# A change to a kernel

A Trainium2 kernel in raw Bass. Each change is traced through the code before it is run; then its result is given, and at the end why.

## The inputs

From the reference program:

~~~python
D_MODEL = 1024
BATCH = 1
SEQ = 512
DEPTH = 2
GRID_W = 64
CTX_LEN = 256
HEAD_DIM = 64
GROUP_W = D_MODEL // 4
N_HEADS = GROUP_W // HEAD_DIM
N_KV_HEADS = N_HEADS // 2
GQ = N_HEADS // N_KV_HEADS
KV_W = N_KV_HEADS * HEAD_DIM
IN_W = 5 * GROUP_W + 2 * (GROUP_W + 2 * KV_W)
SHORT_CONV = 3
CONF_CONV = 31
WINDOW = 128
Q_BLOCK = 128
N_EXPERTS = 16
EXPERT_FF = D_MODEL
CAPACITY_FACTOR = 2
ROPE_THETA = 10000.0
EPS = 1e-6
DEPTH_2 = 1
GDN_HEADS = 4
GDN_HEAD_DIM = 128
GDN_WIDTH = GDN_HEADS * GDN_HEAD_DIM
CONV_WIDTH = 4
CHUNK = 64
SWA_HEADS = 8
SWA_HEAD_DIM = 64
SWA_WIDTH = SWA_HEADS * SWA_HEAD_DIM
DILATED_CONFIGS = ((128, 1), (512, 4), (2048, 16))
BAND_BLOCK = 128
MIX_WIDTH = GDN_WIDTH + SWA_WIDTH
IN_SIZES = (3 * GDN_WIDTH, GDN_WIDTH, GDN_HEADS, GDN_HEADS, SWA_WIDTH, SWA_WIDTH, SWA_WIDTH)
IN_COLS = sum(IN_SIZES)
IN_SPLITS = tuple(int(c) for c in np.cumsum(IN_SIZES)[:-1])
D_FF = 2816
FFN_CONV_WIDTH = 3
RMS_EPS = 1e-6
L2_EPS = 1e-6
def setup_inputs(seed=0):
    out = dict(first_inputs(seed))
    for name, value in second_inputs(seed + 1).items():
        if name != "x":
            out[name + "_2"] = value
    return out
def setup_inputs(seed=0):
    import zlib
    import numpy as np
    out = dict(_drawn_inputs(seed))
    spreads = {}
    factors = {'ada_b': 2.932,
     'norm1_g': 6.313,
     'norm2_g': 6.537,
     'conv_b_b': 64.0,
     'conv_ln_g': 200.0,
     'conv_ln_b': 200.0,
     'sink': 8.0,
     'q_norm_g': 57.565,
     'k_norm_g': 179.969,
     'final_g': 4.461,
     'ln1_2': 3.564,
     'gdn_norm_2': 6.349,
     'ln2_2': 11.122,
     'ln_f_2': 21.485}
    for name, (base, spread) in spreads.items():
        noise = np.random.default_rng([zlib.crc32(name.encode()), seed]).standard_normal(out[name].shape)
        drawn = base * np.exp(spread * noise) if base else spread * noise
        out[name] = __import__('jax').numpy.asarray(drawn.astype(out[name].dtype))
    for name, factor in factors.items():
        out[name] = (out[name] * factor).astype(out[name].dtype)
    return out
~~~

## The kernel

This version passes the check below. Parts that the changes do not touch are left out, as marked.

~~~python
import numpy as np
import concourse.bass as bass
from concourse import mybir
from contextlib import ExitStack
F32 = mybir.dt.float32
F32R = mybir.dt.float32r
U32 = mybir.dt.uint32
ALU = mybir.AluOpType
ACT = mybir.ActivationFunctionType
AX = mybir.AxisListType
D = 1024
NRING = 3
# ... lines 13 to 15 left out
COLUMNS = (6, 7, 8, 9, 0, 1, 2, 3, 4, 5)
NEG = -1.0e30
EPS = 1e-6
# ... lines 19 to 22 left out
NVEC = V_FC + 66
# ... lines 24 to 27 left out
NCONST = C_TOK + 6
class Done:
    def __init__(self, sem):
        self.sem, self.n, self.at, self.sure = sem, 0, {}, False
# ... lines 32 to 54 left out
        k, before = self.slots[self.i % len(self.slots)], {}
# ... lines 56 to 68 left out
def weight_steps(ada_w, w_in, w_out, w_gate, w_up, w_down, w_in2, w_out2, w_gate2, w_up2, w_down2):
    loads, steps = [], []
# ... lines 71 to 89 left out
    def ada(l, units):
        for u in units:
            add(ada_w[l, :, u * 512:(u + 1) * 512], 8, 512, "raw")
    ada(0, range(4))
    for l in range(2):
# ... lines 95 to 102 left out
        for half in (0, 512):
# ... lines 104 to 114 left out
        if l == 1:
            for ld in loads[first + 1:wide]:
# ... lines 117 to 122 stand in the diff
    add(w_in2[:, 1536:2048], 8, 512, "k")
# ... lines 124 to 127 left out
    for half in (0, 512):
# ... lines 129 to 133 left out
        for half in (0, 512):
            add(w_down2[r0:r1, half:half + 512], (r1 - r0) // 128, 512, "k")
    for ld in loads[second:]:
        ld["slots"] = (0, 1, 2, 3)
    turn, slots, last, count = -1, (), {}, {}
    q, last_q, nq, wide, split = -1, {}, 0, None, None
    for ld in loads:
# ... lines 141 to 143 left out
        ld.update(slot=k, n=count[k], before=last.get(k), after=split if k > 3 else None)
        last[k] = ld
        for st in ld["steps"]:
# ... lines 147 to 149 left out
            q = (q + 1) % NQ
# ... lines 151 to 156 stand in the diff
        while done < len(steps) and done <= used + LOOK:
            if not steps[done]["raw"] and steps[done]["after"] is not None and used <= steps[done]["after"]:
# ... lines 159 to 164 left out
    T = 6
# ... lines 166 to 191 left out
        for what, after in (("mean", "centre"), ("var", "variance")):
# ... lines 193 to 232 left out
    for _ in later:
# ... lines 234 to 245 left out
    T = 6 if need_ctx else 4
    plan, late, work = [], [], []
    picked, routed, sent, done, given, spreads = set(), set(), [], {}, set(), set()
# ... lines 249 to 349 left out
def program(nc, vecs, rows, frow, heads, consts, hconst, bias, x, ctxt, ada_w, w_in, w_out, router,
            w_gate, w_up, w_down, w_in2, w_out2, w_gate2, w_up2, w_down2, out):
    with ExitStack() as es:
        def sb(name, *shape):
            return es.enter_context(nc.sbuf_tensor(name, list(shape), F32))
        def sem(name):
            return es.enter_context(nc.semaphore(name))
        VEC = sb("VEC", 128, NVEC)
        ROW = sb("ROW", 128, NROW)
        CON = sb("CON", 128, NCONST)
        RT_W = sb("ROUTER", 128, 2, 8, 32)
        X = sb("X", 128, 6, D)
# ... lines 362 to 365 left out
        MODS2 = sb("MODS", 128, 2, 48, 2)
        MSC2 = sb("MSC", 128, 2, 2, 8, 2)
        SCT = sb("SCT", 128, 8, 2)
        SM = sb("SM", 128, 512)
        IDX = es.enter_context(nc.sbuf_tensor("IDX", [128, 4], U32))
        SLOT = es.enter_context(nc.sbuf_tensor("SLOT", [64, 64], U32))
        HROWS = nc.dram_tensor("hrows", (768, D), F32, kind="Internal").ap()
        XROWS = nc.dram_tensor("xrows", (768, D), F32, kind="Internal").ap()
        S32 = sb("S32", 128, 8, 32)
        SEL = SM[:, 400:416]
# ... lines 376 to 381 left out
        VECY, TM0, TM1 = sb("VECY", 128, 1024)[:, :], sb("TM0", 128, 512)[:, :], sb("TM1", 128, 512)[:, :]
        PS = es.enter_context(nc.psum_tensor("PS", [128, 4096], F32))
# ... lines 384 to 396 stand in the diff
            return shaped(RF, off, dims)
# ... lines 398 to 401 left out
        loads, steps, ahead = weight_steps(ada_w, w_in, w_out, w_gate, w_up, w_down, w_in2, w_out2, w_gate2,
                                           w_up2, w_down2)
# ... lines 404 to 416 left out
        def held(*key):
            k = where.get(key, (0,))
# ... lines 419 to 424 stand in the diff
        QKT = [rf(6144, 3, 768), rf(8448, 3, 768)]
        T1, T2, RTB = ar(6144, 384), ar(6528, 384), [ar(6912, 384), ar(7296, 384)]
# ... lines 427 to 440 left out
        HE = [ar(11200, 512), ar(11712, 512), ar(12224, 512)]
# ... lines 442 to 448 left out
        def streams(l):
            return ((0, 0, 4), (1, 4, 2))
# ... lines 451 to 460 left out
        UP = [rf(4608, 512), rf(5120, 512)]
        CT, CU = [rf(5632, 512), rf(6144, 512)], [rf(6656, 512), rf(7168, 512)]
# ... lines 463 to 476 stand in the diff
        EB2, ET2, SB2 = [rf(2048, 512), rf(2560, 512)], [rf(3072, 512), rf(3584, 512)], [rf(4096, 512), rf(4608, 512)]
        BIAS = [ar(14336, 512), ar(14848, 512)]
# ... lines 479 to 487 left out
        YAT = rf(4096, 4, 512)
        YH2, YL2 = asp(0, 8, 512), asp(4096, 8, 512)
        HN3 = ar(11264, 4, 1024)
# ... lines 491 to 494 left out
        def ffn_plan():
            for part, (r0, r1) in enumerate(FFN):
                for c0 in range(r0, r1, 512):
                    nt = min(4, (r1 - c0) // 128)
# ... lines 499 to 504 stand in the diff
                    for st in ld["before"]["steps"]:
                        if st["raw"]:
                            e.wait_ge(pe, P["w", st["i"]])
                        elif st["pool"]:
                            e.wait_ge(pool, G["lo", st["i"]])
                        else:
                            e.wait_ge(dve, V["lo", st["i"]])
# ... lines 512 to 517 stand in the diff
            def bank(ring, key, *free):
                k, before = ring.take(*free)
                for s, n in before:
                    e.wait_ge(s, n)
                where[key] = k
                return held(*key)
# ... lines 524 to 534 left out
            def turned(o, width, parts, *names):
                for i, a in enumerate(parts):
                    n = a.shape[0]
                    ins = e.transpose(o[0:a.shape[1], width * i:width * i + n], a, CON[0:n, C_ID:C_ID + n])
                ins.then_inc(pe, P(*names))
            def ada(ring, l, u, q):
                if q == 3:
                    o = bank(ring, ("adat", l, u), (V, ("mods", l, u)))
                    e.wait_ge(act, A["adarow", l, u])
                    for c in range(4):
                        ins = e.matmul(o[:, 2 * c:2 * c + 2], ROW4[:, 128 * c:128 * c + 128], SEL[:, 0:2], start=True, stop=True)
                    ins.then_inc(pe, P(("adat", l, u)))
                    return
                if q == 0:
                    bank(ring, ("ada", l, u), (A, ("adarow", l, u)))
                o = held("ada", l, u)
                st, w, _ = weights()
# ... lines 552 to 563 stand in the diff
                    st, h, lo = weights()
                    for s, t0, n in parts:
# ... lines 566 to 574 stand in the diff
# ... lines 575 to 681 left out
            def mix_out(l, need_ctx):
                nt = 6 if need_ctx else 4
                src = [YT[:, j, :] for j in range(4)] + [YT2[:, j, :] for j in range(4)]
                for half in range(2):
                    for _ in range(2):
                        st, w, _ = weights()
                        for t in range(nt):
# ... lines 689 to 700 left out
                            elif names:
# ... lines 702 to 713 stand in the diff
                    for s, t0, n in streams(l)[:2 if need_ctx else 1]:
                        e.wait_ge(act, A["h2T", l, j0 + 2, s])
                        e.wait_ge(dve, V["h2T", l, j0 + 3, s])
# ... lines 717 to 740 left out
            def experts(l, need_ctx):
# ... lines 742 to 744 left out
                    def tokens(ins=None):
                        for i in range(4):
                            j, r = st["k0"] + i, 64 * (i % 2)
                            ins = e.matmul(a[r:r + 64, :], xs[:, j, 0:64], w[:, i, :], start=j < 2, stop=j > 5)
                        return ins
# ... lines 750 to 758 left out
                for what, *k in plans[l][1]:
# ... lines 760 to 827 left out
                    elif what == "send":
# ... lines 829 to 831 left out
                        if t == half == 0:
                            e.wait_ge(act, A["route", l, g, 0])
# ... lines 834 to 847 stand in the diff
                    ins.then_inc(pe, P(("w", st["i"]), name[1]))
            def tokens(name, on, k, hi, lo_):
                for n in range(0, k, 2):
                    st, h, lo = weights()
                    for t in range(4):
                        if n == 0:
                            bank(every, (*name, t), (on, (*name, t)))
                        o, z = held(*name, t), tiles4[t]
                        for i in range(2):
                            j = n + i
                            e.matmul(o, hi[:, j, z], h[:, i, :], start=j == 0, stop=False)
                            e.matmul(o, hi[:, j, z], lo[:, i, :], start=False, stop=False)
                            ins = e.matmul(o, lo_[:, j, z], h[:, i, :], start=False, stop=j == k - 1)
                        names = [(*name, t)] if n == k - 2 else []
                        if t == 3:
# ... lines 863 to 873 stand in the diff
# ... lines 874 to 901 left out
            def delta_rule():
# ... lines 903 to 961 left out
                for t, z in enumerate(tiles4):
# ... lines 963 to 986 left out
# ... lines 987 to 997 stand in the diff
                project(l, need_ctx)
                attend(l, need_ctx)
# ... lines 1000 to 1008 stand in the diff
                o = bank(every, ("bg", i), (A, ("beta",)) if i == 0 else (V, ("graw",)))
# ... lines 1010 to 1019 left out
# ... lines 1020 to 1028 stand in the diff
                    e.wait_ge(dve, V["gl", FFN[part][1] // 128 - 1])
                    for half in range(2):
                        tokens(("down2", part, half), V, nf, GH, GL)
        def scalar(e):
            todo = iter(ahead)
            def weights():
                for st in next(todo):
# ... lines 1036 to 1045 left out
                    e.activation(h, load_buffer(ld)[:, js, cs], ACT.Copy).then_inc(act, A(("hi", st["i"])))
            def ada(l, u, q):
                if q < 2:
                    weights()
                elif q == 2:
                    e.wait_ge(pe, P["adaq", l, u, 1])
# ... lines 1052 to 1076 stand in the diff
                    weights()
# ... lines 1078 to 1176 left out
            def mix_out(l):
                for _ in range(4):
# ... lines 1179 to 1189 stand in the diff
                e.wait_ge(pe, P["parts", l, 0])
# ... lines 1191 to 1273 left out
            def tokens(name, k, dst=None):
                for n in range(0, k, 2):
                    weights()
                if dst is not None:
                    for t in range(4):
                        e.wait_ge(pe, P[(*name, t)])
                        e.activation(dst[:, t, :], held(*name, t), ACT.Copy).then_inc(act, A((*name, t)))
            def columns(names, fin):
                for name in names:
                    weights()
                    fin(name)
# ... lines 1285 to 1329 left out
            def delta_rule():
# ... lines 1331 to 1364 left out
                for t in range(4):
# ... lines 1366 to 1374 left out
                    e.activation(os_, held("o", t), ACT.Square).then_inc(act, A(("osq", t)))
                    e.wait_ge(dve, V["oms", t])
                    e.activation(SM[:, 212:216], SM[:, 212:216], ACT.Sqrt).then_inc(act, A(("orms", t)))
                    e.activation(Z[:, t, :], Z[:, t, :], ACT.Silu).then_inc(act, A(("zsilu", t)))
# ... lines 1379 to 1425 stand in the diff
            weights()
            e.wait_ge(pe, P["bg", 0])
            e.activation(BR, held("bg", 0)[0:4, :], ACT.Sigmoid).then_inc(act, A(("beta",)))
# ... lines 1429 to 1440 left out
            for j in (4, 5, 6, 7, 0, 1, 2, 3):
# ... lines 1442 to 1446 left out
                    e.wait_ge(act, A["yaT", 3])
# ... lines 1448 to 1457 stand in the diff
                for n, (f, _) in enumerate(pairs):
                    weights()
                    g_ = GS[(slot + n) % 6]
                    e.wait_ge(dve, V["gate", f])
                    e.activation(g_, g_, ACT.Silu).then_inc(act, A(("gsilu", f)))
                for n, (f, fl) in enumerate(pairs):
                    weights()
                    e.wait_ge(dve, V["gu", f])
                    if part and f == FFN[1][0] // 128:
                        e.wait_ge(pe, P["down2", 0, 1, 3])
                    e.activation(GH[:, fl, :], GS[(slot + n) % 6], ACT.Copy).then_inc(act, A(("gh", f)))
                slot += len(pairs)
                if pairs[-1][0] == FFN[part][1] // 128 - 1:
# ... lines 1471 to 1481 stand in the diff
                for st in next(todo):
# ... lines 1483 to 1489 left out
            def ada(l, u, q):
                if q < 2:
                    weights()
                    return
                if q < 4:
                    return
                qv = V_L + l * V_LN + V_ADA + 4 * u
                m_ = MODS2[:, l, 4 * u:4 * u + 4, :]
                e.wait_ge(pe, P["adat", l, u])
                b4 = held("adat", l, u)[:, 0:8].rearrange("p (c s) -> p c s", s=2)
                e.tensor_tensor(m_, b4, VEC[:, qv:qv + 4].unsqueeze(2).to_broadcast([128, 4, 2]), ALU.add
                                ).then_inc(dve, V(("mods", l, u)))
                for i, (s, n) in enumerate(((1, V_N1), (4, V_N2))):
                    if u == 2 * s + 1:
                        g = VEC[:, V_L + l * V_LN + n:V_L + l * V_LN + n + 8].unsqueeze(2).to_broadcast([128, 8, 2])
# ... lines 1505 to 1531 stand in the diff
                vb = V_L + l * V_LN
# ... lines 1533 to 1754 left out
            def mix_out(l, need_ctx):
# ... lines 1756 to 1758 left out
                for half in range(2):
                    z = slice(512 * half, 512 * half + 512)
                    for t in range(nt):
                        s = 0 if t < 4 else 1
                        e.wait_ge(pe, P["mix", l, half, t])
                        e.wait_ge(act, A["spread", l, 2, s, 1])
                        if half * nt + t > 3:
                            n = half * nt + t - 4
# ... lines 1767 to 1776 stand in the diff
                                        ).then_inc(dve, V(("h2T", l, j, s)))
# ... lines 1778 to 1822 left out
            def experts(l, need_ctx):
# ... lines 1824 to 1827 left out
                for what, *k in plans[l][1]:
# ... lines 1829 to 1927 left out
                    elif what == "send":
# ... lines 1929 to 1931 left out
                        if g:
# ... lines 1933 to 1939 stand in the diff
                    for t in range(4):
# ... lines 1941 to 1946 stand in the diff
# ... lines 1947 to 1985 left out
            def delta_rule():
# ... lines 1987 to 2039 left out
                for t in range(4):
# ... lines 2041 to 2061 left out
                    e.tensor_tensor(o3, held("o", t).rearrange("p (h d) -> p h d", d=128),
                                    r4.unsqueeze(2).to_broadcast([128, 4, 128]), ALU.mult).then_inc(dve, V(("onorm", t)))
# ... lines 2064 to 2066 left out
                    e.wait_ge(act, A["zsilu", t])
# ... lines 2068 to 2100 stand in the diff
                convolve(C[:, f, :], ("qkvc", f), 4, lambda j: VEC[:, V_CQ + 12 * j + f:V_CQ + 12 * j + f + 1])
# ... lines 2102 to 2104 left out
            e.tensor_scalar(GR, held("bg", 1)[0:4, :], SM[0:4, 501:502], None, ALU.add).then_inc(dve, V(("graw",)))
# ... lines 2106 to 2121 left out
            for j in (4, 5, 6, 7, 0, 1, 2, 3):
                src = YBT[:, j - 4, :] if j >= 4 else YAT[:, j, :]
# ... lines 2124 to 2131 stand in the diff
                for n, (f, _) in enumerate(pairs):
                    weights()
                    g_ = GS[(slot + n) % 6]
                    e.wait_ge(pe, P["gate", f])
                    e.wait_ge(dve, V.n)
                    convolve(g_, ("gate", f), 3, lambda j: VEC[:, V_FC + 22 * j + f:V_FC + 22 * j + f + 1])
                for n, (f, fl) in enumerate(pairs):
# ... lines 2139 to 2144 left out
                    e.tensor_tensor(GL[:, fl, :], g_, GH[:, fl, :].bitcast(F32), ALU.subtract).then_inc(dve, V(("gl", f)))
                slot += len(pairs)
# ... lines 2147 to 2158 stand in the diff
                for _ in range(n):
# ... lines 2160 to 2283 left out
    bias = np.zeros((8, 128, 512), f)
# ... lines 2285 to 2304 left out
    rows = [g["gdn_norm_2"][0], g["sink"][0], g["sink"][1]]
    for l in range(2):
        rows += [g["q_norm_g"][l]] * 4 + [g["k_norm_g"][l]] * 2
    con, hc, bias = tables()
# ... lines 2309 to 2328 left out
~~~

## The check

Each version is built for the chip and then run in the instruction-level simulator with its race detector on. The run must end, and the outputs must be finite and agree with the reference within bounds. A version can fail by a data race, a semaphore race, a deadlock, NaN or inf, wrong values, a read of memory that it has not written, or a refusal by the build. The simulator fills memory that was never written with NaN and refuses most reads of bytes that still belong to an earlier tile.

## Change 1, to the kernel above

~~~diff
--- before.py
+++ after.py
@@ -117,6 +117,7 @@
                 ld["slots"] = (0, 1, 2, 3)
         for ld in loads[wide:]:
             ld["slots"] = (4, 5, 6, 0, 1, 2) + (3,) * l
+            ld["expert"] = True
     second = len(loads)
     for c0 in (0, 512, 1024):
         add(w_in2[:, c0:c0 + 512], 8, 512, "f")
@@ -151,6 +152,8 @@
             st.update(q=q, after=wide, before=last_q.get(q), pool=nq % 2 == 1)
             split, last_q[q] = st["i"], st
             nq += 1
+    next(ld for ld in loads if "expert" in ld and ld["before"] and "expert" in ld["before"])["rows"] = True
+    next(ld for ld in loads if ld["slot"] == NRING)["sums"] = True
     ahead, done = [], 0
     for used in range(len(steps)):
         now = []
@@ -384,13 +387,14 @@
         IDN, ONE = CON[:, C_ID:C_ID + 128], CON[:, C_ONE:C_ONE + 128]
         IOT = CON[:, C_IOTA:C_IOTA + 64]
         pe, act, dve, pool = sem("pe_done"), sem("act_done"), sem("dve_done"), sem("pool_done")
-        consts_in, tokens_in, stored = sem("consts_in"), sem("tokens_in"), sem("stored")
+        vectors_in, masks_in, consts_in, stored = (sem(n) for n in ("vectors_in", "masks_in", "consts_in", "stored"))
+        tokens_in = [sem("x_in"), sem("ctx_in")]
         rows_out, gathered = sem("rows_out"), sem("gathered")
         sums_out, added, sums_in = sem("sums_out"), sem("added"), [sem(f"sums_in{t}") for t in range(6)]
         rows_in, mask_in, bias_in = sem("rows_in"), sem("mask_in"), [sem(f"bias_in{i}") for i in range(2)]
         weights_in = [sem(f"weights_in{i}") for i in range(NRING + 4)]
         P, A, V, G = Done(pe), Done(act), Done(dve), Done(pool)
-        N_CONSTS = 16 * 6
+        N_CONSTS = 16 * 4
         def ar(off, *dims):
             return shaped(AR, off, dims)
         def rf(off, *dims):
@@ -419,6 +423,7 @@
             return PS[:, 512 * k[0]:512 * k[-1] + 512]
         HTH, HTL = rr(0, 8, 768), rr(6144, 8, 768)
         HN = QKV = ar(0, 6, 1024)
+        HF = [VECY[:, 0:512], VECY[:, 512:1024]]
         AB, CH, UB, SG = ar(6144, 2, 768), ar(7680, 2, 768), ar(9216, 2, 768), ar(10752, 2, 768)
         YT, YT2 = ar(12288, 4, 768), rf(0, 4, 768)
         EB, ETB = [rf(3072, 768), rf(3840, 768), VECY[:, 0:768]], [rf(o, 768) for o in (4608, 5376, 10752, 11520)]
@@ -463,14 +468,14 @@
         DN = [rf(7680, 512), rf(8192, 512)]
         CD, CE = [rf(8704, 512), rf(9216, 512)], [rf(9728, 512), rf(10240, 512)]
         HTH2, HTL2 = rr(0, 8, 512), rr(4096, 8, 512)
-        HN2 = ar(0, 4, 1024)
+        XG, HN2, JUNK = ar(0, 4, 1024), ar(4096, 4, 1024), [ar(8192, 1024), ar(9216, 1024)]
         KTOK, VTOK = ar(0, 4, 4, 128), ar(2048, 4, 4, 128)
         C = ar(4096, 12, 512)
         Z = ar(10240, 4, 512)
         VB = ar(12288, 4, 512)
         QB, KB = rf(8192, 4, 512), rf(10240, 4, 512)
         HROW = ar(14336, 1024)[0:4, :]
-        FG = ar(12288, 1024)
+        FG = VECY
         BR, GR = VECY[0:4, 0:512], VECY[0:4, 512:1024]
         AZ = TM0[0:4, :]
         YBT = rf(0, 4, 512)
@@ -499,6 +504,17 @@
                     yield part, r0, [(c0 // 128 + c, (c0 - r0) // 128 + c) for c in range(nt)]
         def sync(e):
             for ld in loads:
+                if "rows" in ld:
+                    for t in range(6):
+                        e.wait_ge(pool, G["x", 0, 1, t])
+                        e.dma_start(XROWS[128 * t:128 * t + 128, :], X[:, t, :]).then_inc(sums_out, 16)
+                    for t in range(6):
+                        e.wait_ge(dve, V["hn", "0b", t])
+                        e.dma_start(HROWS[128 * t:128 * t + 128, :], HN[:, t, :]).then_inc(rows_out, 16)
+                if "sums" in ld:
+                    for t in range(6):
+                        e.wait_ge(added, 32 * 16)
+                        e.dma_start(X[:, t, :], XROWS[128 * t:128 * t + 128, :]).then_inc(sums_in[t], 16)
                 if ld["after"] is not None:
                     e.wait_ge(pe, P["w", ld["after"]])
                 if ld["before"] is not None:
@@ -512,6 +528,10 @@
                 elif ld["slot"] == NRING:
                     e.wait_ge(dve, V["hn", "1a", 5])
                 e.dma_start(load_buffer(ld), ld["src"]).then_inc(weights_in[ld["slot"]], 16)
+            for t in range(4):
+                e.wait_ge(dve, V["out", t])
+                e.dma_start(out[128 * t:128 * t + 128, :], HN3[:, t, :]).then_inc(stored, 16)
+            e.wait_ge(stored, 64)
         def tensor(e):
             todo, freed = iter(steps), {}
             every = Ring([(i,) for i in range(8)], freed)
@@ -552,12 +572,23 @@
                 for i in range(4):
                     ins = e.matmul(o[32 * i:32 * i + 32, :], S32[:, st["k0"] + i, :], w[:, i, :], start=q == 0, stop=q == 1)
                 ins.then_inc(pe, P(("w", st["i"]), ("adaq", l, u, q)))
+            def turn_tiles(hn, key, name, free):
+                for j in range(8):
+                    bank(every, name(j), free(j))
+                for t in range(4):
+                    e.wait_ge(dve, V["hn", key, t])
+                    for j in range(8):
+                        ins = e.transpose(held(*name(j))[:, 128 * t:128 * t + 128], hn[:, t, 128 * j:128 * j + 128], IDN)
+                        if t == 3:
+                            ins.then_inc(pe, P(name(j)))
+            def turn_context(key, name, free):
+                for j in range(8):
+                    o = bank(every, name(j), free(j))
+                    e.wait_ge(dve, V["hn", key, 5])
+                    turned(o, 128, [HN[:, 4 + i, 128 * j:128 * j + 128] for i in range(2)], name(j))
             def turn_hidden(l):
-                for j in range(8):
-                    for s, t0, n in streams(l):
-                        o = bank(every, ("hT", l, j, s), (V, ("hT", l, j, s)))
-                        e.wait_ge(dve, V["hn", f"{l}a", t0 + n - 1])
-                        turned(o, 128, [HN[:, t0 + i, 128 * j:128 * j + 128] for i in range(n)], ("hT", l, j, s))
+                turn_tiles(HN, f"{l}a", lambda j: ("hT", l, j, 0), lambda j: (A, ("hT", l, j, 0)))
+                turn_context(f"{l}a", lambda j: ("hT", l, j, 1), lambda j: (A, ("hT", l, j, 1)))
             def project(l, need_ctx):
                 parts = [(0, 0, 512)] + ([(1, 512, 256)] if need_ctx else [])
                 for f in COLUMNS:
@@ -566,9 +597,11 @@
                         on, name = (V, ("pf", l, f, s)) if f in (4, 5) else (A, ("pf", l, f, s))
                         o = bank(every, ("pf", l, f, s), (on, name))[:, 0:n]
                         z = slice(t0, t0 + n)
-                        if f == COLUMNS[0]:
-                            e.wait_ge(dve, V["hT", l, 7, 1])
                         for j in range(8):
+                            if f == COLUMNS[0]:
+                                e.wait_ge(dve, V["hT", l, j, s])
+                            if f == COLUMNS[-1]:
+                                e.wait_ge(dve, V["hT", l, j, 1])
                             e.matmul(o, h[:, j, :], HTH[:, j, z], start=j == 0, stop=False)
                             e.matmul(o, h[:, j, :], HTL[:, j, z], start=False, stop=False)
                             ins = e.matmul(o, lo[:, j, :], HTH[:, j, z], start=False, stop=j == 7)
@@ -702,12 +735,9 @@
                                 ins.then_inc(pe, P(*names))
             def route(l, need_ctx):
                 T = 6 if need_ctx else 4
-                for j in range(8):
-                    for s, t0, n in streams(l)[:2 if need_ctx else 1]:
-                        on = (V if j % 2 else A, ("h2T", l, j, s))
-                        o = bank(every, ("h2T", l, j, s), on)
-                        e.wait_ge(dve, V["hn", f"{l}b", t0 + n - 1])
-                        turned(o, 128, [HN[:, t0 + i, 128 * j:128 * j + 128] for i in range(n)], ("h2T", l, j, s))
+                turn_tiles(HN, f"{l}b", lambda j: ("h2T", l, j, 0), lambda j: (V if j % 2 else A, ("h2T", l, j, 0)))
+                if need_ctx:
+                    turn_context(f"{l}b", lambda j: ("h2T", l, j, 1), lambda j: (V if j % 2 else A, ("h2T", l, j, 1)))
                 for s, t0, n in streams(l)[:2 if need_ctx else 1]:
                     bank(every, ("parts", l, s), (V if s else A, ("parts", l, s)))
                 for j0 in (0, 4):
@@ -834,14 +864,13 @@
                             e.wait_ge(dve, V["y", l, 2 * g + 1])
                         e.matmul(o, st_[:, 128 * t:128 * t + 128], yb[:, z], start=True, stop=True).then_inc(
                             pe, P(("send", l, g, t, half)))
-            def columns(names, *before):
+            def columns(names, fresh=None):
                 for c, name in enumerate(names):
                     st, h, lo = weights()
                     o = bank(every, name[1], (name[0], name[1]))
-                    if c == 0:
-                        for s, n in before:
-                            e.wait_ge(s, n)
                     for j in range(8):
+                        if c == 0 and fresh is not None:
+                            e.wait_ge(dve, V[fresh, j])
                         e.matmul(o, h[:, j, :], HTH2[:, j, :], start=j == 0, stop=False)
                         e.matmul(o, h[:, j, :], HTL2[:, j, :], start=False, stop=False)
                         ins = e.matmul(o, lo[:, j, :], HTH2[:, j, :], start=False, stop=j == 7)
@@ -863,11 +892,6 @@
                             ins.then_inc(pe, P(("w", st["i"]), *names))
                         elif names:
                             ins.then_inc(pe, P(*names))
-            def turn_hidden2(hn, name, key):
-                for j in range(8):
-                    o = bank(every, (name, j), (V, (name, j)))
-                    e.wait_ge(dve, V["hn", key, 3])
-                    turned(o, 128, [hn[:, i, 128 * j:128 * j + 128] for i in range(4)], (name, j))
             def second_attention():
                 n_items = len(heads2)
                 for i in range(n_items + 3):
@@ -987,11 +1011,16 @@
                     o = bank(every, ("yaT", t), (A, ("yaT", t)))
                     e.wait_ge(dve, V["gated", t])
                     turned(o, 128, [OS[t % 2][:, hz] for hz in tiles4], ("yaT", t))
-            e.wait_ge(consts_in, N_CONSTS)
             e.wait_ge(dve, V["s4"])
             for u in range(4):
-                for q in (0, 1, 3):
+                for q in range(2):
                     ada(every, 0, u, q)
+                if u == 0:
+                    e.wait_ge(dve, V["sel"])
+                else:
+                    ada(every, 0, u - 1, 3)
+            ada(every, 0, 3, 3)
+            e.wait_ge(consts_in, N_CONSTS)
             for l in range(2):
                 need_ctx = l == 0
                 turn_hidden(l)
@@ -1000,9 +1029,8 @@
                 mix_out(l, need_ctx)
                 route(l, need_ctx)
                 experts(l, need_ctx)
-            turn_hidden2(HN2, "xT", "2b")
-            ready = (dve, V["xT", 7])
-            columns([(V, ("qkvc", f)) for f in range(12)], ready)
+            turn_tiles(HN2, "2b", lambda j: ("xT", j), lambda j: (V, ("xT", j)))
+            columns([(V, ("qkvc", f)) for f in range(12)], "xT")
             tokens(("z",), A, 8, HTH2, HTL2)
             st, h, lo = weights()
             for i in range(2):
@@ -1020,9 +1048,9 @@
             e.wait_ge(dve, V["y2", 3])
             for half in range(2):
                 tokens(("mix2", half), V, 8, YH2, YL2)
-            turn_hidden2(HN3, "x3T", "2c")
+            turn_tiles(HN3, "2c", lambda j: ("x3T", j), lambda j: (V, ("x3T", j)))
             for part, r0, pairs in ffn_plan():
-                columns([(V, ("gate", f)) for f, _ in pairs], (dve, V["x3T", 7]))
+                columns([(V, ("gate", f)) for f, _ in pairs], "x3T")
                 columns([(V, ("gu", f)) for f, _ in pairs])
                 if pairs[-1][0] == FFN[part][1] // 128 - 1:
                     nf = (FFN[part][1] - r0) // 128
@@ -1052,25 +1080,29 @@
                     if u or l:
                         e.wait_ge(pe, P["adat", *((l, u - 1) if u else (0, 11))])
                     e.activation(ROW4, held("ada", l, u), ACT.Copy).then_inc(act, A(("adarow", l, u)))
-            def normalise(dst, key, tiles, *before, arrive=None):
-                for s, n in before:
-                    e.wait_ge(s, n)
-                for t in tiles:
-                    if arrive is not None:
-                        e.wait_ge(arrive[t], 16)
-                    e.activation(dst[:, t, :], X[:, t, :], ACT.Square, accum_out=SM[:, t:t + 1]
-                                 ).then_inc(act, A(("ss", key, t)))
-                rs = SM[:, 6:6 + len(tiles)]
-                e.wait_ge(dve, V["ms", key])
-                e.activation(rs, rs, ACT.Sqrt).then_inc(act, A(("rms", key)))
+            def square(dst, key, t, src, c):
+                e.activation(dst, src[:, t, :], ACT.Square, accum_out=SM[:, c + t:c + t + 1]).then_inc(act, A(("ss", key, t)))
+            def root(key, t, c):
+                e.wait_ge(dve, V["ms", key, t])
+                e.activation(SM[:, c + t:c + t + 1], SM[:, c + t:c + t + 1], ACT.Sqrt).then_inc(act, A(("rms", key, t)))
+            def normalise(dst, key, ready):
+                for t, (sm, n) in enumerate(ready):
+                    e.wait_ge(sm, n)
+                    square(dst[:, t, :], key, t, X, 0)
+                    if t:
+                        root(key, t - 1, 6)
+                root(key, len(ready) - 1, 6)
             def split_hidden(l):
-                for j in range(8):
-                    for s, t0, n in streams(l):
-                        z = slice(128 * t0, 128 * (t0 + n))
+                for s, t0, n in streams(l):
+                    z = slice(128 * t0, 128 * (t0 + n))
+                    for j in range(8):
                         e.wait_ge(pe, P["hT", l, j, s])
-                        e.activation(HTH[:, j, z], held("hT", l, j, s)[:, 0:128 * n], ACT.Identity,
-                                     bias=MODS2[:, l, j, s:s + 1], scale=MSC2[:, l, 0, j, s:s + 1]
-                                     ).then_inc(act, A(("hT", l, j, s)))
+                        if j > 1 or s:
+                            e.wait_ge(dve, V["hT", l, j - 2, s] if j > 1 else V["hT", l, j + 6, 0])
+                        for o in (HF[j % 2][:, 0:128 * n], HTH[:, j, z]):
+                            ins = e.activation(o, held("hT", l, j, s)[:, 0:128 * n], ACT.Identity,
+                                               bias=MODS2[:, l, j, s:s + 1], scale=MSC2[:, l, 0, j, s:s + 1])
+                            ins.then_inc(act, A(*([] if o.dtype == F32 else [("hT", l, j, s)])))
             def project(l, need_ctx):
                 parts = [(0, 0, 512)] + ([(1, 512, 256)] if need_ctx else [])
                 for f in COLUMNS:
@@ -1179,11 +1211,9 @@
                     weights()
             def route(l, need_ctx):
                 T = 6 if need_ctx else 4
-                for j in range(0, 8, 2):
-                    for s, t0, n in streams(l)[:2 if need_ctx else 1]:
+                for s, t0, n in streams(l)[:2 if need_ctx else 1]:
+                    for j in range(0, 8, 2):
                         e.wait_ge(pe, P["h2T", l, j, s])
-                        if j == s == 0:
-                            e.wait_ge(pe, P["mix", l, 1, T - 1])
                         e.activation(HT[:, j, 128 * t0:128 * (t0 + n)], held("h2T", l, j, s)[:, 0:128 * n], ACT.Identity,
                                      bias=MODS2[:, l, 24 + j, s:s + 1], scale=MSC2[:, l, 1, j, s:s + 1]
                                      ).then_inc(act, A(("h2T", l, j, s)))
@@ -1379,47 +1409,50 @@
                     e.wait_ge(pe, P["yaT", t])
                     e.activation(YAT[:, :, z], held("yaT", t).rearrange("p (a b) -> p a b", b=128), ACT.Copy
                                  ).then_inc(act, A(("yaT", t)))
-            e.dma_start(VEC[:, :], vecs).then_inc(consts_in, 16)
-            e.dma_start(CON[:, :], consts).then_inc(consts_in, 16)
+            e.dma_start(VEC[:, :], vecs).then_inc(vectors_in, 16)
+            e.dma_start(CON[:, :], consts).then_inc(masks_in, 16)
+            e.dma_start(X[:, 0:4, :], x.rearrange("(t p) d -> p t d", p=128)).then_inc(tokens_in[0], 16)
+            e.dma_start(X[:, 4:6, :], ctxt.rearrange("(t p) d -> p t d", p=128)).then_inc(tokens_in[1], 16)
+            e.wait_ge(vectors_in, 16)
+            e.activation(SCT[:, :, :], VEC[:, 0:16].rearrange("p (a j) -> p j a", a=2), ACT.Sigmoid
+                         ).then_inc(act, A(("sct",)))
             e.dma_start(ROW[:, :], rows.to_broadcast([128, NROW])).then_inc(consts_in, 16)
             for l in range(2):
                 e.dma_start(RT_W[:, l, :, :], router[l].rearrange("(j p) e -> p j e", p=128)).then_inc(consts_in, 16)
             e.dma_start(SM[0:4, 500:502], heads).then_inc(consts_in, 16)
-            e.dma_start(X[:, 0:4, :], x.rearrange("(t p) d -> p t d", p=128)).then_inc(tokens_in, 16)
-            e.dma_start(X[:, 4:6, :], ctxt.rearrange("(t p) d -> p t d", p=128)).then_inc(tokens_in, 16)
+            for q in range(3):
+                ada(0, 0, q)
+            normalise(HN, "0a", [(tokens_in[0], 16)] * 4 + [(tokens_in[1], 16)] * 2)
+            for u in range(1, 4):
+                for q in (2, 0, 1):
+                    ada(0, u, q)
             e.wait_ge(consts_in, N_CONSTS)
-            e.activation(SCT[:, :, :], VEC[:, 0:16].rearrange("p (a j) -> p j a", a=2), ACT.Sigmoid
-                         ).then_inc(act, A(("sct",)))
-            for u in range(4):
-                for q in range(3):
-                    ada(0, u, q)
             for l in range(2):
                 need_ctx = l == 0
                 T = 6 if need_ctx else 4
-                if l == 0:
-                    normalise(HN, "0a", range(6), (tokens_in, 32))
-                else:
-                    normalise(HN, "1a", range(6), (pe, P["pick", 0, 7, 7]), arrive=sums_in)
+                if l:
+                    e.wait_ge(pe, P["pick", 0, 7, 7])
+                    normalise(HN, "1a", [(sums_in[t], 16) for t in range(6)])
                 split_hidden(l)
                 project(l, need_ctx)
                 attend(l, need_ctx)
                 mix_out(l)
-                normalise(HN, f"{l}b", range(T), (pool, G["x", l, 1, T - 1]), (pe, P["mix", l, 1, T - 1]))
-                for t in range(0 if l else T):
-                    e.dma_start(XROWS[128 * t:128 * t + 128, :], X[:, t, :]).then_inc(sums_out, 16)
-                for t in range(0 if l else T):
-                    e.wait_ge(dve, V["hn", f"{l}b", t])
-                    e.dma_start(HROWS[128 * t:128 * t + 128, :], HN[:, t, :]).then_inc(rows_out, 16)
+                normalise(HN, f"{l}b", [(pool, G["x", l, 1, t]) for t in range(T)])
                 route(l, need_ctx)
+                if l:
+                    e.wait_ge(pe, P["logits", 1])
+                    e.dma_start(FG, frow[0:1, :].to_broadcast([128, D])).then_inc(rows_in, 16)
                 experts(l, need_ctx)
-                for t in range(0 if l else T):
-                    e.wait_ge(added, 32 * 16)
-                    e.dma_start(X[:, t, :], XROWS[128 * t:128 * t + 128, :]).then_inc(sums_in[t], 16)
-            e.wait_ge(dve, V["sent", 1, 7, 3, 1])
-            e.dma_start(FG, frow[0:1, :].to_broadcast([128, D])).then_inc(rows_in, 16)
+            for t in range(4):
+                e.wait_ge(dve, V["sent", 1, 7, t, 1])
+                square(JUNK[0], "2a", t, X, 0)
+                e.wait_ge(dve, V["xg", t])
+                square(JUNK[1], "2b", t, XG, 16)
+                root("2a", t, 6)
+                if t:
+                    root("2b", t - 1, 20)
+            root("2b", 3, 20)
             e.dma_start(HROW, hconst).then_inc(mask_in, 16)
-            normalise(HN2, "2a", range(4))
-            normalise(HN2, "2b", range(4), (dve, V["xg", 3]))
             split2(HTH2, "xT", V_LN1)
             columns([("qkvc", f) for f in range(12)], silu_conv)
             tokens(("z",), 8, Z)
@@ -1448,10 +1481,8 @@
                 e.activation(YH2[:, j, :], src, ACT.Copy).then_inc(act, A(("y2", j)))
             for half in range(2):
                 tokens(("mix2", half), 8)
-            e.wait_ge(dve, V["mix2", 1, 3])
-            e.wait_ge(pe, P["mix2", 1, 3])
+            normalise(HN3, "2c", [(dve, V["mix2", 1, t]) for t in range(4)])
             e.dma_start(VECY, frow[1:2, :].to_broadcast([128, D])).then_inc(rows_in, 16)
-            normalise(HN3, "2c", range(4))
             split2(HTH2, "x3T", V_LN2)
             slot = 0
             for part, r0, pairs in ffn_plan():
@@ -1471,11 +1502,7 @@
                     nf = (FFN[part][1] - r0) // 128
                     for half in range(2):
                         tokens(("down2", part, half), nf)
-            normalise(HN3, "2d", range(4), (dve, V["down2", 1, 1, 3]), (pe, P["down2", 1, 1, 3]))
-            for t in range(4):
-                e.wait_ge(dve, V["out", t])
-                e.dma_start(out[128 * t:128 * t + 128, :], HN3[:, t, :]).then_inc(stored, 16)
-            e.wait_ge(stored, 64)
+            normalise(HN3, "2d", [(dve, V["down2", 1, 1, t]) for t in range(4)])
         def vector(e):
             todo = iter(ahead)
             def weights():
@@ -1505,27 +1532,39 @@
                         e.wait_ge(dve, V.n)
                         e.scalar_tensor_tensor(MSC2[:, l, i, :, :], MODS2[:, l, 8 * s:8 * s + 8, :], 1.0, g, ALU.add,
                                                ALU.mult).then_inc(dve, V(("msc", l, i)))
-            def normalise(dst, key, tiles):
-                n = len(tiles)
-                rs = SM[:, 6:6 + n]
-                e.wait_ge(act, A["ss", key, n - 1])
-                e.tensor_scalar(rs, SM[:, 0:n], 1.0 / D, EPS, ALU.mult, ALU.add).then_inc(dve, V(("ms", key)))
-                e.wait_ge(act, A["rms", key])
+            def mean_square(key, t, c=0):
+                e.wait_ge(act, A["ss", key, t])
+                e.tensor_scalar(SM[:, 6 + t:7 + t], SM[:, t:t + 1], 1.0 / D, EPS, ALU.mult, ALU.add).then_inc(dve, V(("ms", key, t)))
+            def scaled(dst, key, t, gain=None):
+                rs = SM[:, 6 + t:7 + t]
+                e.wait_ge(act, A["rms", key, t])
                 e.reciprocal(rs, rs).then_inc(dve, V())
                 e.wait_ge(dve, V.n)
-                for t in tiles:
-                    e.tensor_scalar(dst[:, t, :], X[:, t, :], rs[:, t:t + 1], None, ALU.mult
-                                    ).then_inc(dve, V(("hn", key, t)))
+                if gain is None:
+                    e.tensor_scalar(dst[:, t, :], X[:, t, :], rs, None, ALU.mult).then_inc(dve, V(("hn", key, t)))
+                else:
+                    e.scalar_tensor_tensor(dst[:, t, :], X[:, t, :], rs, gain, ALU.mult, ALU.mult).then_inc(dve, V(("out", t)))
+            def behind(dst, key, t, last, gain=None):
+                if t:
+                    mean_square(key, t - 1)
+                if t > 1:
+                    scaled(dst, key, t - 2, gain)
+                if t == last:
+                    scaled(dst, key, last - 1, gain)
+                    mean_square(key, last)
+                    scaled(dst, key, last, gain)
+            def normalise(dst, key, n):
+                for t in range(n):
+                    mean_square(key, t)
+                    if t:
+                        scaled(dst, key, t - 1)
+                scaled(dst, key, n - 1)
             def split_hidden(l):
-                for j in range(8):
-                    for s, t0, n in streams(l):
-                        z, tmp = slice(128 * t0, 128 * (t0 + n)), TM0[:, 0:128 * n]
+                for s, t0, n in streams(l):
+                    z = slice(128 * t0, 128 * (t0 + n))
+                    for j in range(8):
                         e.wait_ge(act, A["hT", l, j, s])
-                        e.wait_ge(dve, V.n)
-                        e.tensor_scalar(tmp, held("hT", l, j, s)[:, 0:128 * n], MSC2[:, l, 0, j, s:s + 1],
-                                        MODS2[:, l, j, s:s + 1], ALU.mult, ALU.add).then_inc(dve, V())
-                        e.wait_ge(dve, V.n)
-                        e.tensor_tensor(HTL[:, j, z], tmp, HTH[:, j, z].bitcast(F32), ALU.subtract
+                        e.tensor_tensor(HTL[:, j, z], HF[j % 2][:, 0:128 * n], HTH[:, j, z].bitcast(F32), ALU.subtract
                                         ).then_inc(dve, V(("hT", l, j, s)))
             def project(l, need_ctx):
                 parts = [(0, 0, 512)] + ([(1, 512, 256)] if need_ctx else [])
@@ -1767,10 +1806,12 @@
                             e.wait_ge(pool, G["x", l, n // nt, n % nt])
                         e.tensor_tensor(TMPB[(half * nt + t) % 4], held("mix", l, half, t), GATE1[s][:, z], ALU.mult
                                         ).then_inc(dve, V(("mix", l, half, t)))
+                        if half:
+                            behind(HN, f"{l}b", t, nt - 1)
             def route(l, need_ctx):
                 T = 6 if need_ctx else 4
-                for j in range(1, 8, 2):
-                    for s, t0, n in streams(l)[:2 if need_ctx else 1]:
+                for s, t0, n in streams(l)[:2 if need_ctx else 1]:
+                    for j in range(1, 8, 2):
                         e.wait_ge(pe, P["h2T", l, j, s])
                         e.tensor_scalar(HT[:, j, 128 * t0:128 * (t0 + n)], held("h2T", l, j, s)[:, 0:128 * n],
                                         MSC2[:, l, 1, j, s:s + 1], MODS2[:, l, 24 + j, s:s + 1], ALU.mult, ALU.add
@@ -1933,7 +1974,7 @@
                             e.wait_ge(dve, V["sent", l, g - 1, t, half])
                         e.tensor_tensor(X[:, t, z], held("send", l, g, t, half), X[:, t, z], ALU.add
                                         ).then_inc(dve, V(("sent", l, g, t, half)))
-            def tokens(name, k, residual=False):
+            def tokens(name, k, residual=False, key=None, gain=None):
                 for n in range(0, k, 2):
                     weights()
                 if residual:
@@ -1941,6 +1982,10 @@
                         z = slice(512 * name[-1], 512 * name[-1] + 512)
                         e.wait_ge(pe, P[(*name, t)])
                         e.tensor_tensor(X[:, t, z], held(*name, t), X[:, t, z], ALU.add).then_inc(dve, V((*name, t)))
+                        if key and name[-1]:
+                            if gain is not None and t == 2:
+                                e.wait_ge(rows_in, 32)
+                            behind(HN3, key, t, 3, gain)
             def convolve(o, name, taps, vcol, *finish):
                 b = held(*name)
                 e.tensor_scalar(o, b, vcol(taps - 1), None, ALU.mult).then_inc(dve, V())
@@ -2068,33 +2113,57 @@
                     e.wait_ge(dve, V.n)
                     e.tensor_tensor(os_, os_, Z[:, t, :], ALU.mult).then_inc(dve, V(("gated", t)))
             e.memset(S32[:, :, :], 0.0).then_inc(dve, V())
-            e.wait_ge(consts_in, N_CONSTS)
-            e.tensor_reduce(SEL[:, :], IDN.rearrange("p (a b) -> p b a", a=4)[:, 0:16, :], AX.X, ALU.add).then_inc(dve, V())
+            e.wait_ge(vectors_in, 16)
             e.wait_ge(dve, V.n)
             cv = VEC[:, 0:16].rearrange("p (a j) -> p j a", a=2)
             e.wait_ge(act, A["sct",])
             e.tensor_tensor(S32[:, :, 0:2], SCT[:, :, :], cv, ALU.mult).then_inc(dve, V(("s4",)))
+            e.wait_ge(masks_in, 16)
+            e.tensor_reduce(SEL[:, :], IDN.rearrange("p (a b) -> p b a", a=4)[:, 0:16, :], AX.X, ALU.add).then_inc(dve, V(("sel",)))
+            normalise(HN, "0a", 6)
             for u in range(4):
-                for q in (0, 1, 4):
+                for q in (4, 0, 1):
                     ada(0, u, q)
+            e.wait_ge(consts_in, N_CONSTS)
             for l in range(2):
                 need_ctx = l == 0
                 T = 6 if need_ctx else 4
-                normalise(HN, f"{l}a", range(6))
+                if l:
+                    normalise(HN, "1a", 6)
                 split_hidden(l)
                 project(l, need_ctx)
                 attend(l, need_ctx)
                 mix_out(l, need_ctx)
-                normalise(HN, f"{l}b", range(T))
                 route(l, need_ctx)
                 experts(l, need_ctx)
-            normalise(HN2, "2a", range(4))
+            def norm_scale(t):
+                r2, rr_ = SM[:, 20 + t:21 + t], SM[:, 24 + t:25 + t]
+                e.wait_ge(act, A["rms", "2b", t])
+                e.reciprocal(r2, r2).then_inc(dve, V())
+                e.wait_ge(dve, V.n)
+                e.tensor_scalar(rr_, r2, SM[:, 6 + t:7 + t], None, ALU.mult).then_inc(dve, V())
+                e.wait_ge(dve, V.n)
+                e.tensor_scalar(HN2[:, t, :], XG[:, t, :], rr_, None, ALU.mult).then_inc(dve, V(("hn", "2b", t)))
             e.wait_ge(rows_in, 16)
             for t in range(4):
-                e.wait_ge(dve, V["hn", "2a", t])
-                e.tensor_tensor(X[:, t, :], HN2[:, t, :], FG, ALU.mult).then_inc(dve, V(("xg", t)))
-            normalise(HN2, "2b", range(4))
+                r, r2 = SM[:, 6 + t:7 + t], SM[:, 20 + t:21 + t]
+                e.wait_ge(dve, V["sent", 1, 7, t, 1])
+                e.tensor_tensor(XG[:, t, :], X[:, t, :], FG, ALU.mult).then_inc(dve, V(("xg", t)))
+                mean_square("2a", t)
+                if t:
+                    norm_scale(t - 1)
+                e.wait_ge(act, A["rms", "2a", t])
+                e.reciprocal(r, r).then_inc(dve, V())
+                e.wait_ge(act, A["ss", "2b", t])
+                e.wait_ge(dve, V.n)
+                e.tensor_scalar(r2, SM[:, 16 + t:17 + t], r, r, ALU.mult, ALU.mult).then_inc(dve, V())
+                e.wait_ge(dve, V.n)
+                e.tensor_scalar(r2, r2, 1.0 / D, EPS, ALU.mult, ALU.add).then_inc(dve, V(("ms", "2b", t)))
+            norm_scale(3)
             split2(HTH2, HTL2, "xT", V_LN1)
+            for t in range(4):
+                e.wait_ge(dve, V["hn", "2b", t])
+                e.tensor_scalar(X[:, t, :], XG[:, t, :], SM[:, 6 + t:7 + t], None, ALU.mult).then_inc(dve, V())
             for f in range(12):
                 weights()
                 e.wait_ge(pe, P["qkvc", f])
@@ -2124,8 +2193,7 @@
                 e.wait_ge(act, A["y2", j])
                 e.tensor_tensor(YL2[:, j, :], src, YH2[:, j, :].bitcast(F32), ALU.subtract).then_inc(dve, V(("y2", j)))
             for half in range(2):
-                tokens(("mix2", half), 8, True)
-            normalise(HN3, "2c", range(4))
+                tokens(("mix2", half), 8, True, "2c")
             split2(HTH2, HTL2, "x3T", V_LN2)
             slot = 0
             for part, r0, pairs in ffn_plan():
@@ -2147,12 +2215,7 @@
                 if pairs[-1][0] == FFN[part][1] // 128 - 1:
                     nf = (FFN[part][1] - r0) // 128
                     for half in range(2):
-                        tokens(("down2", part, half), nf, True)
-            normalise(HN3, "2d", range(4))
-            e.wait_ge(rows_in, 32)
-            for t in range(4):
-                e.wait_ge(dve, V["hn", "2d", t])
-                e.tensor_tensor(HN3[:, t, :], HN3[:, t, :], VECY, ALU.mult).then_inc(dve, V(("out", t)))
+                        tokens(("down2", part, half), nf, True, "2d" if part else None, VECY)
         def gpsimd(e):
             todo = iter(ahead)
             def weights(n=1):
~~~

### Trace

1. The diff, in order.
- `weight_steps`: marks expert loads; flags one load `rows`, the first load on slot 3 `sums`.
- Semaphores: `vectors_in`, `masks_in`, two token semaphores; `N_CONSTS` becomes 64.
- Buffers: `HF` over VECY; `XG` AR 0–4096, `HN2` 4096–8192, `JUNK` 8192–10240; `FG` becomes VECY.
- `sync` takes over the XROWS, HROWS, `sums_in` and output DMAs.
- `tensor`: `turn_tiles`/`turn_context`, per-j waits in `project` and `columns`, ada order with adat one unit late.
- `scalar`: per-tile `square`/`root`, both HF and HTH from ScalarE, new start order, FG load after the logits, fused 2a/2b.
- `vector`: `mean_square`, `scaled`, `behind`, new `split_hidden`, `norm_scale`, gain folded into the output.

2. Constants. `consts_in` now counts ROW, two routers and heads: 4 × 16 = 64 = `N_CONSTS`. VEC is covered by `wait_ge(vectors_in, 16)` on ScalarE and VectorE before SCT and S32. CON is covered by `wait_ge(masks_in, 16)` before SEL. Does TensorE read CON too early? Its first ada matmuls read S32 and weights; before adat 0 it waits `V["sel"]`, which follows `masks_in`. Every transpose is later. Closed. GpSimd's own start is left out.

3. Ada start. TensorE: u0 q0 q1, wait sel, u1 q0 q1, adat 0, u2, adat 1, u3, adat 2, adat 3. ScalarE: weights 0 and 1, adarow 0, normalise 0a, then adarow 1 (waits adaq 1 and adat 0), weights 2 and 3, and so on. VectorE: s4, sel, normalise, then per u the mods (waits adat u) and two weights. Could adat 0 wait on something stuck? It needs adarow 0, issued before the normalise; adarow 1 needs adat 0, which follows only raw steps. Raw steps need no ScalarE or VectorE split. No cycle.

4. Normalise pipeline, T = 6. ScalarE: sq0, sq1, root0, sq2, root1 ... sq5, root4, root5. VectorE: ms0, ms1, scaled0, ms2, scaled1 ... ms5, scaled4, scaled5. root0 needs ms0, scaled0 needs root0, which stands after sq1; sq1 needs only the tokens. The last pair: root5 needs ms5, issued before scaled4. No cycle. Columns t and 6+t are private to the tile; `e.wait_ge(dve, V.n)` stands between the reciprocal and its pointer-scalar use, as the Trainium skill's VectorE page demands of a same-engine read after write.

5. `behind`, nt = 6. t=1: ms0; t=2: ms1, scaled0; t=5: ms4, scaled3, then scaled4, ms5, scaled5. For nt = 4, t=3: ms2, scaled1, scaled2, ms3, scaled3. Every tile once. ms0 at t=1 needs sq0, which needs `G["x", l, 1, 0]`, which needs the mix product already issued. Closed for deadlock.

6. Removed waits: `P["mix", l, 1, T-1]` before HN writes and before HT writes. HN is AR 0–6144; mix reads YT at AR 12288–15360 and YT2 in RF, so HN tile 0 may be written while mix tile 5 runs. Attention's readers on TensorE precede the mix, and matmuls complete in program order. HT is written after `P["h2T", l, 0, 0]`, a larger pe count than every mix. ScalarE has also waited all `G["x", l, 1, t]` by then. Where TMPB and GATE1 lie is left out; the printed lines show no overlap.

7. `turn_tiles` takes all eight banks before transposing. After the mix, their occupants are freed by VectorE increments needing nothing from the transposes. Four transposes fill disjoint 128-column parts of each bank and do not accumulate, which the PSUM page of the Trainium skill allows even with `first_mm`. `turn_context` then reuses the banks after `A["hT", l, j, 0]`; VectorE no longer reads these banks, so ScalarE's release is enough.

8. `HF`. ScalarE writes HF[j%2], then HTH, and only the second carries the name; both precede VectorE's wait. Reuse: j=2 waits `V["hT", l, 0, s]`; s=1, j=0 waits (6, 0); j=1 waits (7, 0). For l=0 VECY is fresh; for l=1 the wait on `P["pick", 0, 7, 7]` comes after the attention that used `EB[2]`. Project waits V hT per j, and the last column waits stream 1 as well, which covers l=1, where the context has no column part. HTL = full − rounded, as before.

9. `sync`, rows. The flagged load is the first load marked `expert` whose slot last held another load so marked. Its six XROWS stores wait the pool's x; the HROWS stores wait hn 0b. Do those need a later load? They need mix weights, which come before `loads[wide:]`. The flagged load itself must wait expert work. Closed.

10. `sync`, sums. The first slot-3 load previously waited `V["hn", "1a", 5]`, itself dependent on the sums. Now the sums are issued just before that load, after `added` reaches 512. Could an earlier layer-1 load wait on layer-1 matmuls? That depends on how slots turn when the list becomes (0,1,2,3); those lines are left out. With rotation through the list, slot 3 is met before a wrap. X writes follow hn 0b and the accumulates. Each `sums_in[t]` gets one 16.

11. Layer-1 end. XG = X·FG; ss2b·r·r/D + EPS is the mean square of the scaled row; rr = r·r2, HN2 = XG·rr; later X = XG·r. The values agree with the old two-step form. Order: ScalarE sq2a t, sq2b t (after xg t), root2a t, root2b t−1; VectorE xg t, ms2a t, norm_scale t−1, r, ms2b t. norm_scale(0) at t=1 needs root2b 0, which follows root2a 1, which needs ms2a 1, already issued. norm_scale(3) closes the end. VectorE writes XG after its own last `sent`, so after all sends. Only `JUNK[0]` at AR 8192–9216 may be written while later sends still run; the places of `yb` and `st_` are left out, so this stays open, with no overlap shown.

12. FG in VECY. The DMA waits `P["logits", 1]`, after attention's EB reads; VectorE waits `rows_in` 16. BR overwrites VECY after root2b 3, which follows the ms2b count and so xg 3. The second VECY load comes after normalise 2c, and VectorE waits 32 at t == 2, exactly before scaled 0. Two increments, the first consumed before the second is issued: no semaphore race. Whether experts use VECY as scratch is not printed.

13. HN3 for 2c and 2d. 2c writes AR 11264–15360 while mix2 reads YH2/YL2 within 0–8192, if `asp` is a split view of AR. 2d writes it while the last down2 group reads GH and GL. Their offsets are left out; no printed line puts their second part in HN3. `out` is incremented by `scaled` with gain, and `sync` waits it per tile before the store; 4 × 16 = 64 closes the end.

14. X rewrite after 2b: it waits hn 2b, reads XG and SM 6+t; XG's successor KTOK and HN2's successor C are written only after `qkvc`, which follows the transposes. Closed.

15. Weighing. No certain fault appears. The riskiest new accesses are the early HN, HN3 and JUNK writes beside unfinished matmuls, and the blocking sums DMA on sync; what closes them as far as printed is `G["x", l, 1, t]`, the disjoint offsets, and the slot-3 load's earlier dependence on hn 1a. The forecast is a pass, with a data race as the main alternative.

Verdict before the run: it passes the check (chance of passing: 71 in 100).

### Result

The version failed with a data race.

~~~text
RaceCondition: Single-core race (core 0)
READ(MSC) without proper synchronization with prior op WRITE(MSC) which is DVE instruction #26, but this READ is only synchronized with DVE instructions through #25.
Prior Instruction I-17750 : DVE TensorScalarPtr wait:S[dve_done]>=25 out=[dt.float32@MSC_set:[[64, 128], [1, 16]]] in=[dt.float32@MODS_set+16:[[192, 128], [1, 16]], 1, dt.float32@VEC_set+64:[[422, 128], [1, 8], [0, 2]]] op0=AluOpType.add reverse0=False op1=AluOpType.mult reverse1=False apply_transpose=False is_tensor_scalar_addr=False is_scalar_tensor_tensor=True is_tensor_tensor_scan=False negate_second_output=False  update:S[dve_done]++1
Current Instruction I-13753 : ACT Activation wait:S[pe_done]>=13 out=[dt.float32@VECY_set:[[1024, 128], [1, 512]]] in=[dt.float32@PS_set:[[4096, 128], [1, 512]], dt.float32@MODS_set:[[192, 128], [1, 1]], dt.float32@MSC_set:[[64, 128], [1, 1]], 0] func=ActivationFunctionType.Identity  update:S[act_done]++1
~~~

## Trying a fix

ScalarE's `split_hidden` uses `MSC2` as its scale, and the message's ACT read into VECY (`HF`) is ordered only behind VectorE's increment 25; the write of MSC is 26. Counted: memset, s4 and sel make 3; `normalise(HN, "0a", 6)` adds 18; four mods reach 25; `msc` follows at `u == 3` as 26. The old order issued "0a" after the ada units, so the transposes' wait on hn covered `msc`. The change put `normalise(HN, "0a", 6)` before `ada(0, u, q)`; hn now ends at 21, and a bank released by the last mods likely brings the 25. The repair must order ScalarE's reads after `msc`. A wait at the reader keeps the early normalise. In `route`, `behind` still follows the layer's modulation, likely covering its other read.

~~~diff
--- before.py
+++ after.py
@@ -1094,4 +1094,5 @@
                 root(key, len(ready) - 1, 6)
             def split_hidden(l):
+                e.wait_ge(dve, V["msc", l, 0])
                 for s, t0, n in streams(l):
                     z = slice(128 * t0, 128 * (t0 + n))
~~~

The wait for `msc` covers increment 26 and all mods before it, so both MSC and MODS are ready for every activation of `split_hidden`. VectorE reaches `msc` needing only adat 3, whose adarow ScalarE issued earlier, so no cycle arises, and no count changes. Layer 1 likely has its `msc` before the hidden split already. The remaining risk is a fault this early race hid: the JUNK or HN3 writes beside unfinished matmuls, or the sums on sync. Chance of passing: 66 in 100.

The patched version deadlocked.

~~~text
DeadlockException: Deadlock detected!
simulate(): machine quiescent with 61 timeline(s) still parked — deadlock:
  core 0 I-14504: parked on SemWait { wait: SyncWait { sync_type: semaphore, id: 100, ant_name: Some("pe_done"), wait_mode: sem_ge_imm, wait_value: Some(317), wait_reg: None }, receive_overhead_ns: 8 }
  core 0 I-14505: parked on DeviceAcquire { device: Engine { engine: Activation, component: WAIT_STAGE }, role: OTHER, parts: DeviceParts { mask: 65535, mode: 0 } }
  core 0 I-14507: parked on DeviceAcquire { device: Engine { engine: Activation, component: WAIT_STAGE }, role: OTHER, parts: DeviceParts { mask: 65535, mode: 0 } }
  core 0 I-14508: parked on DeviceAcquire { device: Engine { engine: Activation, component: WAIT_STAGE }, role: OTHER, parts: DeviceParts { mask: 65535, mode: 0 } }
[cut]
~~~

### A second try, on top of the first

The first fault is gone: the run passes the race and now meets a deadlock that it hid. Act parks on `pe_done` at 317, so TensorE never gets there; the rest is cut. The change put the row stores into the in-order stream of `sync`, before the first load marked `expert` whose slot last held another load so marked. Expert loads ahead of it wait on `before` and `after`; if one needs a step that stands behind a gather of `HROWS`, a cycle likely closes. The `sums` block too stands in that in-order stream, behind the first layer-1 loads. The turning of slots is left out. A repair can free both transfers from the loads; ScalarE, which issued them before, does so at both places.

~~~diff
--- before.py
+++ after.py
@@ -118,5 +118,4 @@
         for ld in loads[wide:]:
             ld["slots"] = (4, 5, 6, 0, 1, 2) + (3,) * l
-            ld["expert"] = True
     second = len(loads)
     for c0 in (0, 512, 1024):
@@ -153,6 +152,4 @@
             split, last_q[q] = st["i"], st
             nq += 1
-    next(ld for ld in loads if "expert" in ld and ld["before"] and "expert" in ld["before"])["rows"] = True
-    next(ld for ld in loads if ld["slot"] == NRING)["sums"] = True
     ahead, done = [], 0
     for used in range(len(steps)):
@@ -505,15 +502,4 @@
         def sync(e):
             for ld in loads:
-                if "rows" in ld:
-                    for t in range(6):
-                        e.wait_ge(pool, G["x", 0, 1, t])
-                        e.dma_start(XROWS[128 * t:128 * t + 128, :], X[:, t, :]).then_inc(sums_out, 16)
-                    for t in range(6):
-                        e.wait_ge(dve, V["hn", "0b", t])
-                        e.dma_start(HROWS[128 * t:128 * t + 128, :], HN[:, t, :]).then_inc(rows_out, 16)
-                if "sums" in ld:
-                    for t in range(6):
-                        e.wait_ge(added, 32 * 16)
-                        e.dma_start(X[:, t, :], XROWS[128 * t:128 * t + 128, :]).then_inc(sums_in[t], 16)
                 if ld["after"] is not None:
                     e.wait_ge(pe, P["w", ld["after"]])
@@ -1440,4 +1426,9 @@
                 mix_out(l)
                 normalise(HN, f"{l}b", [(pool, G["x", l, 1, t]) for t in range(T)])
+                for t in range(0 if l else T):
+                    e.dma_start(XROWS[128 * t:128 * t + 128, :], X[:, t, :]).then_inc(sums_out, 16)
+                for t in range(0 if l else T):
+                    e.wait_ge(dve, V["hn", f"{l}b", t])
+                    e.dma_start(HROWS[128 * t:128 * t + 128, :], HN[:, t, :]).then_inc(rows_out, 16)
                 route(l, need_ctx)
                 if l:
@@ -1445,4 +1436,7 @@
                     e.dma_start(FG, frow[0:1, :].to_broadcast([128, D])).then_inc(rows_in, 16)
                 experts(l, need_ctx)
+                for t in range(0 if l else T):
+                    e.wait_ge(added, 32 * 16)
+                    e.dma_start(X[:, t, :], XROWS[128 * t:128 * t + 128, :]).then_inc(sums_in[t], 16)
             for t in range(4):
                 e.wait_ge(dve, V["sent", 1, 7, t, 1])
~~~

The stores again follow `normalise` of "0b" on ScalarE and the sums follow the first layer's experts, an order the passing kernel used, so no load stands before them. Counts of `sums_out`, `rows_out` and `sums_in` stay the same, and the pipelined norms remain. The cycle is inferred from a cut message, so a different one in the left-out expert plans may remain, and the early JUNK and HN3 writes have not been reached by any run. Chance of passing: 48 in 100.

The patched version passed the check.

The run confirms the `msc` wait together with both transfers back on ScalarE; it was not run on a chip. Whether the sums also stood in a cycle is not shown, and the row cycle stays a guess at left-out lines. The patch cures both faults and gives up sync's XROWS, HROWS and `sums_in` DMAs; only the output stores stay there. No further place to mend shows.

## Why change 1 failed

The deciding rule is the Trainium skill's: engines run in parallel and synchronize only through semaphores. Before the change, `V["hn", "0a", ...]` was counted after the MSC write, so waiting for `hT` carried that order to ScalarE. The first repair's wait names the write itself.

The missing order is real on a chip too. Tile 3's j = 0 transpose follows 24 others, so the small VectorE write will likely land first, but nothing guarantees it (not run).

The race hid a deadlock. A DMA issued in one engine's program order starts only when every wait before it there has passed; if one of those waits needs that DMA's result, neither ends. Taking the row stores and the sums out of the load stream removed the deadlock. Which of the two closed the cycle, and through which load, the runs do not tell. A blocked wait also holds back every load behind it, and the runs do not rule out that such a load was needed; the lines that turn the slots are left out.

The trace in hindsight. Step 8 went wrong. It followed HF's reuse and the hT waits but never asked who writes the operand `scale=MSC2[:, l, 0, j, s:s + 1]`. Step 3 noted that VectorE's u loop does "the mods" and stopped there, without the `MSC2` write that follows at `u == 2 * s + 1`, that is u = 3.

Step 4 checked the moved normalise for cycles, private columns and the reciprocal's read after write. It did not ask what `hn` had implied while it stood behind the ada loop. Step 7 ran the bank takes only for the case after the mix, where the first call, in layer 0, shows the gap.

Step 9 ended on "Closed" after asking what the row stores need. It did not ask what the loads in front of them wait for, nor who needs the rows before those loads can be issued. Step 10 put that question for the sums and left it to the unprinted turning of the slots. The deadlock shows that steps 9 and 10 together did not close the load stream; the patched version passed once both transfers had left it.

Step 15 named the HN, HN3 and JUNK writes as the riskiest new accesses. Neither run's fault lay there, and the patched version passed with those writes as the change left them. Step 15 also named the blocking sums DMA on sync, but held it closed by the slot-3 load's earlier dependence.

To carry over. When a block moves ahead of another on one engine, list every write of the block it passed, and check each reader on other engines that had relied on the moved block's later semaphore count, scale and bias operands included. When a DMA moves into another engine's stream, check the waits in front of it as well as its own, and check that what its own waits need does not depend on anything that now stands behind them.
